# A change to a kernel

A Trainium2 kernel in raw Bass. Each change is traced through the code before it is run; then its result is given, and at the end why.

## The inputs

From the reference program:

~~~python
D_MODEL = 1024
BATCH = 1
SEQ = 256
DEPTH = 1
CHUNK = 128
N_SGU_GROUPS = 8
SGU_WIDTH = D_MODEL
SGU_GROUP_DIM = SGU_WIDTH // N_SGU_GROUPS
N_HEADS = 8
HEAD_DIM = 128
ATTN_WIDTH = N_HEADS * HEAD_DIM
Q_BLOCK = 128
D_FF = -(-8 * D_MODEL // (3 * 256)) * 256
EPS = 1e-6
_IN_SIZES = (SGU_WIDTH, SGU_WIDTH, ATTN_WIDTH, ATTN_WIDTH, ATTN_WIDTH, D_MODEL, D_MODEL, N_HEADS)
IN_WIDTH = sum(_IN_SIZES)
IN_SPLITS = tuple(int(s) for s in np.cumsum(_IN_SIZES)[:-1])
GRID_W = 64
N_MEM = 256
HEAD_DIM_2 = 64
MIX_WIDTH = D_MODEL
POOL_WIDTH = MIX_WIDTH // 4
POOL_WINDOWS = (2, 4, 8, 16)
POOL_GROUP = POOL_WIDTH // len(POOL_WINDOWS)
MLSTM_WIDTH = MIX_WIDTH // 4
MLSTM_HEADS = MLSTM_WIDTH // HEAD_DIM_2
MLSTM_CHUNK = 128
MLSTM_CONV = 5
ATTN_Q_WIDTH = MIX_WIDTH // 2
ATTN_Q_HEADS = ATTN_Q_WIDTH // HEAD_DIM_2
ATTN_KV_HEADS = ATTN_Q_HEADS // 4
ATTN_KV_WIDTH = ATTN_KV_HEADS * HEAD_DIM_2
ROPE_THETA = 10000.0
IN_COLS = sum(IN_SPLITS_2)
CA_HEADS = 4
N_EXPERTS = 16
def setup_inputs(seed=0):
    out = dict(first_inputs(seed))
    for name, value in second_inputs(seed + 1).items():
        if name != "x":
            out[name + "_2"] = value
    return out
def setup_inputs(seed=0):
    import zlib
    import numpy as np
    out = dict(_drawn_inputs(seed))
    spreads = {}
    factors = {'norm_mix_g_2': 2.904,
     'pool_scale_2': 4.181,
     'mlstm_norm_g_2': 6.765,
     'q_norm_g_2': 8.0,
     'k_norm_g_2': 8.0,
     'norm_mem_g_2': 8.0,
     'norm_ffn_g_2': 3.372}
    for name, (base, spread) in spreads.items():
        noise = np.random.default_rng([zlib.crc32(name.encode()), seed]).standard_normal(out[name].shape)
        drawn = base * np.exp(spread * noise) if base else spread * noise
        out[name] = jnp.asarray(drawn.astype(out[name].dtype))
    for name, factor in factors.items():
        out[name] = (out[name] * factor).astype(out[name].dtype)
    return out
~~~

## The kernel

This version passes the check below. Parts that the changes do not touch are left out, as marked.

~~~python
from contextlib import ExitStack
import numpy as np
import concourse.bass as bass
from concourse import mybir
F32 = mybir.dt.float32
F32R = mybir.dt.float32r
ALU = mybir.AluOpType
ACT = mybir.ActivationFunctionType
AX = mybir.AxisListType
P = 128
TOK, D = 256, 1024
TT = TOK // P
KT = D // P
NC = 512
# ... lines 15 to 22 left out
AT_H, AT_KV, AT_D = 8, 2, 64
# ... lines 24 to 26 left out
NE, CAP, EFF = 16, 32, 2048
# ... lines 28 to 32 left out
GU_SLOTS = D // P
DN_SLOTS = EFF // NC
E_SLOTS = GU_SLOTS + DN_SLOTS
BODY = 2
# ... lines 37 to 42 left out
ROW = {}
for _n, _k in VECS:
    ROW[_n] = sum(k for _, k in VECS[:len(ROW)])
NROW = sum(k for _, k in VECS)
# ... lines 47 to 53 stand in the diff
NCONST = sum(k for _, k in CONSTS)
ROUNDED = [("neg_gt", P), ("neg_lt", P), ("sel", H1 * P), ("ident", P)]
RCOL = {}
for _n, _k in ROUNDED:
    RCOL[_n] = sum(k for _, k in ROUNDED[:len(RCOL)])
NROUND = RCOL["ident"]
LO_ROW = 32
PAIR_ROWS = LO_ROW + H1
def constants():
    m, n = np.arange(P)[:, None], np.arange(P)[None, :]
    c = np.zeros((P, NCONST), np.float32)
    r = np.zeros((P, NROUND), np.float32)
    def put(name, a):
        c[:a.shape[0], CCOL[name]:CCOL[name] + a.shape[1]] = a
    r[:, RCOL["neg_gt"]:RCOL["neg_gt"] + P] = np.where(n > m, NEG, 0.0)
    r[:, RCOL["neg_lt"]:RCOL["neg_lt"] + P] = np.where(n < m, NEG, 0.0)
    for row in (0, LO_ROW):
        r[row:row + H1, RCOL["sel"]:RCOL["sel"] + H1 * P] = np.repeat(np.eye(H1), P, axis=1)
    put("ident", (m == n) * 1.0)
    put("anti", (m + n == P - 1) * 1.0)
    put("le", (m <= n) * 1.0)
    put("ones", np.ones((P, P)))
# ... lines 76 to 81 stand in the diff
                          (t % 64).astype(np.float32)[:, None] * inv], axis=1).astype(np.float32)
    for name, f in (("cos", np.cos), ("sin", np.sin)):
        put(name, f(ang).astype(np.float32).reshape(TT, P, 32).transpose(1, 0, 2).reshape(P, TT * 32))
    s = np.arange(TOK)[:, None]
    band = np.zeros((P, 4, TT, TOK), np.float32)
    for g, w in enumerate(POOL_WINDOWS):
        lo, hi = np.clip(t - w // 2, 0, TOK), np.clip(t + w // 2, 0, TOK)
        b = ((s >= lo) & (s < hi)) / (hi - lo).astype(np.float32) - (s == t)
        band[:, g] = b.astype(np.float32).reshape(TT, P, TOK).transpose(1, 0, 2)
    return np.concatenate([c, r], axis=1), band.reshape(P, 4 * TT * TOK)
def build(nc, A, out):
    ctx = ExitStack()
    with ctx:
        def sb(name, width, dt=F32, parts=P):
            return ctx.enter_context(nc.sbuf_tensor(name, [parts, width], dt))
        sems = {}
        def sig(name):
            if name not in sems:
                sems[name] = ctx.enter_context(nc.semaphore(name))
            return sems[name]
        x_res = sb("x_res", TT * D)
        sb_b = sb("sb_b", TT * D)
# ... lines 104 to 110 stand in the diff
        GP = sb("GP", TT * 4 * 8)
        M8 = sb("M8", 8, parts=NE)
        power = sb("power", 20)
        bf_col = sb("bf_col", 1, parts=H1)
        junkA = sb("junkA", NC)
# ... lines 116 to 128 left out
        arena = sb("arena", arena_width)
# ... lines 130 to 134 left out
        xn_b, vs_b = at("xn", TT * D), at("vs", TT * D)
# ... lines 136 to 140 left out
        X = x_res[:, :].rearrange("p (t n) -> p t n", t=TT)
# ... lines 142 to 155 left out
        def C(name, w=P, parts=P, off=0):
            return cst[0:parts, CCOL[name] + off:CCOL[name] + off + w]
        def R(name, w=P, parts=P, off=0):
            return round_r[0:parts, RCOL[name] + off:RCOL[name] + off + w]
        ident = C("ident")
# ... lines 161 to 179 left out
        EX = [sb_b[:, 0:768].rearrange("p (d n) -> p d n", d=2), vs_b[:, 512:1280].rearrange("p (d n) -> p d n", d=2)]
        AM = [big[:, 5160:5928].rearrange("p (d n) -> p d n", d=2), vs_b[:, 1280:2048].rearrange("p (d n) -> p d n", d=2)]
        band = aux[:, 0:2048].rearrange("p (g s t) -> p g s t", g=4, s=TT)
        PD = big[0:64, 0:1024].rearrange("p (g t) -> p g t", g=4)
        RQ = xn_b[:, 0:1280].rearrange("p (t i n) -> p t i n", t=TT, n=P)
# ... lines 185 to 191 left out
        SQ4 = [sb_b[:, 0:D], junkA[:, :], vs_b[:, 0:NC]]
        P3 = vs_b[:, :].rearrange("p (h t k) -> p h t k", h=4, t=TT)
# ... lines 194 to 203 left out
        MEMT = vs_b[:, :].rearrange("p (k n) -> p k n", k=KT)
        SIL = sb_b[:, 0:1024].rearrange("p (b c n) -> p b c n", b=2, c=2)
        HT5 = sb_b[:, :].rearrange("p (k n) -> p k n", k=KT)
        SEL = sb_b[:, 0:TT * NE * CAP].rearrange("p (t n) -> p t n", t=TT)
        GS = vs_b[:, 1024:2048].rearrange("p (t n) -> p t n", t=TT)
        XC = x_res[:, 0:256].rearrange("p (k n) -> p k n", k=KT)
        GSC = x_res[:, 256:512].rearrange("p (t r n) -> p t r n", t=TT, r=4)
        GC = x_res[:, 512:768].rearrange("p (t n) -> p t n", t=TT)
        SL = x_res[:, 768:1280]
        HE = x_res[:, 1280:1792]
# ... lines 214 to 219 stand in the diff
        BN = st[:, 132:156].rearrange("p (t c s) -> p t c s", t=TT, c=2)
        MV = st[:, 156:160].rearrange("p (t s) -> p t s", t=TT)
        ZF = st[:, 160:192]
        GT = xn_b[0:16, 0:TOK]
# ... lines 224 to 227 left out
        RS = st[:, 304:324]
# ... lines 229 to 233 left out
        AFF = st[:, 84:116].rearrange("p (t e) -> p t e", t=TT)
# ... lines 235 to 241 left out
        psA = ctx.enter_context(nc.psum_tensor("psA", [P, 4, NC], F32))
        psB = ctx.enter_context(nc.psum_tensor("psB", [P, 4, NC], F32))
# ... lines 244 to 250 left out
        def k_major(w):
            return w.rearrange("(k p) n -> p k n", p=P)
        n_pieces = [0]
        def add(name, parts, halves=None):
# ... lines 255 to 257 left out
            if halves is None:
# ... lines 259 to 309 left out
        def x_place(n, first):
            if first and n in ONCE:
                return ONCE[n], list(ONCE).index(n)
            m = n - sum(i < n for i in ONCE) if first else n - EXTRA
# ... lines 314 to 317 left out
        def pair_count(e, step, count):
            return count if e is None else e * step + (step + count)
        LAST = NE // BODY - 2
        LAST_SUMS = ((0, 0), (1, 0), (0, 1), (1, 1))
        HALF_LOADED = 16 * (len(ONCE) + 1)
        def is_end(n, e):
            return type(e) is int and n == B_SLOTS - 1
        def expert_signal(n, first):
            return sig("extra_loaded" if first and n in ONCE else f"expert_loaded{x_place(n, first)[0]}")
# ... lines 327 to 331 left out
        TURNS = ("n1", "mg", "n2", "n3", "n4", "n5")
        NORMS = ("n1", "n2", "n3", "n5")
        HALVES = power[:, 0:20].rearrange("p (t h) -> p t h", t=TT)
        MEAN = (RR[:, 0:2], VV[:, 0:2], power[:, 0:2])
        ROOTS = dict(n1=(R1, VV[:, 0:2], power[:, 0:2]), ln=MEAN, post1=MEAN, n2=MEAN, post2=MEAN, n3=MEAN,
                     q2=(RS_T[:, :, 0:AT_H], VV_T[:, :, 0:AT_H], HALVES[:, :, 0:AT_H]),
                     k2=(RS_T[:, :, AT_H:10], VV_T[:, :, AT_H:10], HALVES[:, :, AT_H:10]),
                     ml=(RR[:, 0:8], MLV[:, 0:8], power[:, 0:8]), n4=MEAN, n5=MEAN,
                     last0=(RR[:, 0:1], VV[:, 0:1], power[:, 0:1]), last1=(RR[:, 1:2], VV[:, 1:2], power[:, 1:2]))
        SPLIT_TURNS, TILE_TURNS = TURNS[0:5], TURNS[5:6]
        def turn_no(tag, b, t=1):
            if tag in TILE_TURNS:
                return 4 * len(SPLIT_TURNS) + TILE_TURNS.index(tag) * 8 + 4 * t + b + 1
# ... lines 345 to 350 stand in the diff
                return sig("lo2_ready"), n - first + 1
            return sig("lo_ready"), n + 1 - (last + 1 - first) * (n > last)
        def loaded_no(i):
# ... lines 354 to 358 left out
        def _(sp):
            sp.dma_start(ident, A["consts"][:, 0:P]).then_inc(sig("ident_vecs_loaded"), 16)
            sp.dma_start(VROWS, A["vecs"]).then_inc(sig("ident_vecs_loaded"), 16)
            xsrc = A["x"][0].rearrange("(t p) n -> p t n", p=P)
            for t in range(TT):
                sp.dma_start(X[:, t, :], xsrc[:, t, :]).then_inc(sig(f"x{t}_loaded"), 16)
            names = list(where)
            def load(i):
# ... lines 367 to 372 left out
                for b, (dst, src) in enumerate(plan[i]):
                    sp.dma_start(dst, src).then_inc(sig("first_half_loaded") if i + b == 0 else loaded_sem(i), 16)
            load(0)
            load(1)
            sp.dma_start(WS, A["w_spatial_t"]).then_inc(sig("consts_loaded"), 16)
            sp.dma_start(cst[:, P:NCONST], A["consts"][:, P:NCONST]).then_inc(sig("consts_loaded"), 16)
            for i in range(2, N_DENSE - 1):
                load(i)
                if i == 2:
                    sp.dma_start(ROUND_IN, A["consts"][:, NCONST:NCONST + NROUND]).then_inc(sig("rounded_loaded"), 16)
            def expert_load(n, e=None):
                q, j = divmod(n, E_SLOTS)
                if j < GU_SLOTS:
                    w = A["expert_w_gu_2"][0].rearrange("e k n -> (e k) n")
                    row = pair_count(e, BODY * D, q * D + j * P)
                else:
                    w = A["expert_w_down_2"][0].rearrange("e (r k) n -> (e r) (k n)", k=4)
                    row = pair_count(e, BODY * EFF // 4, q * EFF // 4 + (j - GU_SLOTS) * P)
# ... lines 391 to 396 left out
                sp.dma_start(x_slot[x_place(n, e is None)[0]], src).then_inc(expert_signal(n, e is None), 16)
# ... lines 398 to 428 left out
            for t in range(TT):
                for c in range(2):
                    sl = slice(c * NC, (c + 1) * NC)
                    sp.wait_ge(sig(f"y{t}_ready"), c + 1)
                    sp.dma_start(out[0].rearrange("(t p) n -> p t n", p=P)[:, t, sl], XN[:, t, sl]).then_inc(sig("out_stored"), 16)
            sp.wait_ge(sig("out_stored"), 16 * 2 * TT)
        @block.tensor
        def _(pe):
# ... lines 437 to 442 left out
            def done(ins):
                first = list(where)[used[0]] == next(iter(plain_no))
                used[0] += 1
                ins.then_inc(sig("slot_used"), 1 + X_SLOTS * first)
# ... lines 447 to 449 left out
            def wait_h(tag, k, t=1):
                b = k // 2
                pe.wait_ge(sig("hT_act"), copy_no(tag, b, t))
                if b > 0:
                    pe.wait_ge(sig("hT_dve"), copy_no(tag, b - 1, t))
# ... lines 455 to 489 left out
            def keep_warm(spare, n, src=None):
                for _ in range(n):
                    pe.matmul(spare, ident, C("le", spare.shape[1]) if src is None else src, start=True, stop=True)
# ... lines 493 to 500 left out
            def transposes(tag, src, made=None, tiles=range(KT)):
                for t in range(TT):
                    if tag == "n1":
                        pe.wait_ge(sig(f"x{t}_loaded"), 16)
                    elif made is None:
# ... lines 506 to 508 left out
                    for k in tiles:
                        ins = pe.transpose(psB[:, k // 2, (k % 2) * TOK + t * P:(k % 2) * TOK + (t + 1) * P],
                                           src[:, t, k * P:(k + 1) * P], ident)
                        if t == TT - 1 and k % 2 == 1:
                            ins.then_inc(sig("turned"), 1)
# ... lines 514 to 524 stand in the diff
            keep_warm(psA[:, 1, 0:P], 3, ident)
            transposes("n1", X)
            keep_warm(psA[:, 1, :], 2, X[:, 0, 0:NC])
            pe.wait_ge(sig("cols_ready"), 1)
# ... lines 529 to 534 left out
            for t in range(TT):
                ins = pe.matmul(psB[:, 1, t * P:(t + 1) * P], C("ones"), DG[:, t, :], start=True, stop=True)
# ... lines 537 to 634 left out
            for i in range(0, FFT, 4):
                name = f"down{i // 4}"
                for b in range(len(pieces[name])):
                    ks = range(i + 2 * b, i + 2 * b + 2)
                    pe.wait_ge(sig("hf_ready"), ks[-1] // 2 + 1)
# ... lines 640 to 807 left out
            for t in range(TT):
                for i in range(2):
                    ins = pe.transpose(psB[:, 0, i * TOK + t * P:i * TOK + (t + 1) * P], YM[:, t, i * P:(i + 1) * P], ident)
# ... lines 811 to 816 left out
            for t in range(TT):
                for c in range(2):
                    ins = merged(7, t, c)
                    if t == 0:
                        ins.then_inc(sig("tile_mm"), 1)
# ... lines 822 to 827 stand in the diff
                        wait_x(k)
                        ins = pe.matmul(psA[:, f, 0:TOK], w[:, k, (f % 2) * P:(f % 2 + 1) * P], x[:, k, :],
                                        start=(j == 0 and k == 0), stop=(j == 2 and k == KT - 1))
                ins.then_inc(sig("qc_mm" if f % 2 == 0 else "piece_used"), 1)
# ... lines 832 to 837 left out
            def ca_turn(h):
# ... lines 839 to 841 left out
                for t in range(TT):
                    for k in range(2):
                        ins = pe.transpose(psA[:, 2 + h % 2, k * TOK + t * P:k * TOK + (t + 1) * P],
                                           P3[:, h, t, k * P:(k + 1) * P], ident)
# ... lines 846 to 854 left out
            def ca_out(h):
# ... lines 856 to 865 left out
                for t in range(TT):
                    for c in range(2):
                        for j, (x, w) in enumerate(((OCS[0], w_hi), (OCS[1], w_hi), (OCS[0], w_lo))):
                            ins = pe.matmul(psB[:, 2 * c + t, :], x[:, h, t * P:(t + 1) * P], w[:, h % 2, c * NC:(c + 1) * NC],
                                            start=(h == 0 and j == 0), stop=(h == CA_H - 1 and j == 2))
# ... lines 871 to 877 stand in the diff
            queries(1)
            ca_scores(0)
            queries(2)
# ... lines 881 to 891 left out
            ca_values(2)
            ca_out(1)
            ca_values(3)
# ... lines 895 to 924 stand in the diff
            ins.then_inc(sig("picks_mm"), 1)
            keep_warm(psB[:, 3, 0:P], 1)
            pe.wait_ge(sig("picks_ready"), 2)
            pe.matmul(psB[:, 1, 0:NE], C("le"), MKT[:, 0, :], start=True, stop=True)
            pe.matmul(psB[:, 1, NE:2 * NE], C("ones"), MKT[:, 0, :], start=True, stop=False)
            pe.matmul(psB[:, 1, NE:2 * NE], C("le"), MKT[:, 1, :], start=False, stop=True).then_inc(sig("picks_mm"), 1)
            def gather(c0, bank=3, ks=range(KT)):
                for k in ks:
                    for t in range(TT):
                        ins = pe.matmul(psB[:, bank, TOK + k * CAP:TOK + (k + 1) * CAP], XN[:, t, k * P:(k + 1) * P],
                                        SEL[:, t, c0:c0 + CAP] if type(c0) is int else SEL[:, t, bass.ds(c0, CAP)], start=(t == 0), stop=(t == 1))
                ins.then_inc(sig("e_gathered"), 1)
            keep_warm(psB[:, 3, 0:P], 2)
# ... lines 938 to 944 stand in the diff
                        n = q * E_SLOTS + j
                        s, before = x_place(n, e is None)
                        if half == 0:
                            pe.wait_ge(sig("extra_loaded"), HALF_LOADED)
                            return x_slot[s]
                        pe.wait_ge(expert_signal(n, e is None), pair_count(e, 16 * B_SLOTS // X_SLOTS, 16 * (before + 1)))
                        return x_slot[s]
                    first = e is None and q == 0
# ... lines 953 to 958 stand in the diff
                        for o in range(2):
                            for j in range(4):
                                ins = pe.matmul(psB[32 * j:32 * j + 32, o, :], XC[:, k, :],
                                                w[:, o * EFF + j * NC:o * EFF + (j + 1) * NC],
                                                start=(k == 0), stop=(k == GU_SLOTS - 1), skip_group_check=True)
                        ins.then_inc(sig("slot_used"), 1)
                        if k == 3:
                            if first:
                                pe.wait_ge(sig("e_xc"), PARTS)
                            pe.wait_ge(sig("e_gsc"), pair_count(e, BODY, q + 1))
                            for t in range(TT):
                                ins = pe.matmul(psB[:, 3, t * P:(t + 1) * P], GSC[:, t, :, :].rearrange("p r n -> p (r n)"),
                                                ident, start=True, stop=True)
# ... lines 972 to 974 left out
                    for c in range(4):
                        ins = pe.transpose(psB[:, 3, c * P:(c + 1) * P], HE[:, c * P:(c + 1) * P], ident)
                    ins.then_inc(sig("e_he_tr"), 1)
                    pe.wait_ge(sig("e_hte"), pair_count(e, BODY, q + 1))
                    end = type(e) is int and q == BODY - 1
                    if first:
                        pe.wait_ge(sig("sel_ready"), 2)
                    if not end:
                        gather(pair_count(e, BODY * CAP, (q + 1) * CAP))
                    for j in range(DN_SLOTS):
                        if end and j > 0:
                            keep_warm(psB[:, 3, :], 2)
                        for c2 in range(2):
                            if c2 == 0 or end and j == DN_SLOTS - 1:
                                w = expert_slot(GU_SLOTS + j, c2 if end and j == DN_SLOTS - 1 else None)
                            for n in range(2):
                                for r in range(2):
                                    c = 2 * c2 + r
                                    g = 2 * n + r
                                    ins = pe.matmul(psB[32 * g:32 * g + 32, 2, :], HTE[:, c, 32 * j:32 * j + 32],
                                                    w[:, c * D + n * NC:c * D + (n + 1) * NC],
                                                    start=(j == 0 and c2 == 0), stop=(j == DN_SLOTS - 1 and c2 == 1),
                                                    skip_group_check=True)
                        ins.then_inc(sig("slot_used"), 1)
                    pe.wait_ge(sig("e_dn"), pair_count(e, BODY, q + 1))
                    for n, t in LAST_SUMS:
                        pe.matmul(psA[:, 2 * n + t, :], GC[64 * n:64 * n + 64, t, :], DN[64 * n:64 * n + 64, :],
                                  start=False, stop=True, skip_group_check=True).then_inc(sig("sums"), 1)
            expert_pair()
            with pe.Fori(0, LAST) as e:
                expert_pair(e)
            expert_pair(LAST)
# ... lines 1007 to 1020 stand in the diff
                act.wait_ge(sig(x_ready), i + 2)
                a.activation(junk[i], X[:, t, c0:c0 + n], ACT.Square, accum_out=SS[:, i:i + 1]).then_inc(sig("squares"), 1)
            def split_hi(name, b=None):
                for n, view in pieces[name] if b is None else pieces[name][b:b + 1]:
# ... lines 1025 to 1031 left out
                    a.copy(W_HI[n % 2].rearrange("p (k n) -> p k n", k=view.shape[1]), view).then_inc(sig("hi_ready"), 1)
            def operand_hi(tag, row=None, banks=range(4)):
                for b in banks:
                    act.wait_ge(sig("turned"), turn_no(tag, b))
                    for k in (2 * b, 2 * b + 1):
                        src = psB[:, b, (k % 2) * TOK:(k % 2 + 1) * TOK]
                        scale = 1.0 if row is None else cols[:, row + k:row + k + 1]
                        ins = a.activation(HTS[0][:, k, :], src, ACT.Copy, scale=scale)
# ... lines 1040 to 1044 left out
            square("n1", X[:, 0, :])
# ... lines 1046 to 1050 left out
            def from_pair(c, name, dst, func, signal):
                after_slot(act, f"{name}{c}")
                for t in range(TT):
                    ins = a.activation(dst[:, t, c * NC:(c + 1) * NC], psA[:, 2 * c + t, :], func, scale=R1[:, t:t + 1])
# ... lines 1055 to 1062 left out
            a.copy(R("ident"), ident).then_inc(sig("consts_rounded"), 1)
            act.wait_ge(sig("z1_ready"), 1)
            ze, zl = (xn_b[0:H1, i * TOK:(i + 1) * TOK] for i in (1, 2))
            a.activation(ze, ze, ACT.Exp, scale=-1.0).then_inc(sig("z1_exp"), 1)
            act.wait_ge(sig("z1_exp"), 1)
            a.activation(zl, ze, ACT.Ln, bias=1.0).then_inc(sig("z1_ln"), 1)
# ... lines 1069 to 1080 left out
            def exp1(grp):
                act.wait_ge(sig("nm1_ready"), grp + 1)
                for b in range(4):
                    h = 4 * grp + b
                    for t in range(TT):
                        o, n = t * P, (t + 1) * P
                        ins = a.activation(PB[:, h, o:o + n], psB[:, b, o:o + n], ACT.Exp,
                                           bias=NM[:, 8 * t + h:8 * t + h + 1], accum_out=LS[:, 8 * t + h:8 * t + h + 1])
                    ins.then_inc(sig("p1_exp"), 1)
            def turned1(grp):
                act.wait_ge(sig("pt1_tr"), grp + 1)
                a.copy(PTb[:, :, :], psB[:, :, 0:3 * P]).then_inc(sig("pt1_ready"), 1)
# ... lines 1093 to 1117 left out
            def keep_keys(i, ps):
                a.copy(KmT[:, 2 * i:2 * i + 2, :], ps.rearrange("p (f n) -> p f n", f=2)).then_inc(sig("mk_ready"), 1)
# ... lines 1120 to 1144 left out
            a.copy(Vm, psA[:, 2:4, :]).then_inc(sig("mvm_ready"), 1)
            act.wait_ge(sig("gate_mm"), 1)
            a.copy(GT, psA[0:16, 0, 0:TOK]).then_inc(sig("gates_copied"), 1)
            def taps(b):
                act.wait_ge(sig("piece_used"), pieces["mqk"][b][0] + 1)
                act.wait_ge(sig("cq_zero"), 1)
                a.copy(CQ[:, 2 * b:2 * b + 2, 2:2 + TOK], psA[:, 2 + b, :].rearrange("p (f n) -> p f n", f=2)).then_inc(sig("mqk_ready"), 1)
# ... lines 1152 to 1158 left out
            a.activation(ZE[:, :], ZE[:, :], ACT.Exp, scale=-1.0).then_inc(sig("z2_exp"), 1)
            act.wait_ge(sig("z2_exp"), 1)
            a.activation(ZL[:, :], ZE[:, :], ACT.Ln, bias=1.0).then_inc(sig("z2_ln"), 1)
# ... lines 1162 to 1178 left out
            a.copy(OG, psA[:, 0:2, 256:512]).then_inc(sig("mvo_ready"), 1)
# ... lines 1180 to 1205 left out
            a.copy(QK[:, :, AT_H:AT_H + AT_KV, :], psA[:, 2:4, 0:P].rearrange("p t (h d) -> p t h d", d=AT_D)).then_inc(sig("akvup_ready"), 1)
            a.copy(UP, psA[:, 2:4, 2 * P:4 * P]).then_inc(sig("akvup_ready"), 1)
            a.copy(AV, psA[:, 2:4, P:2 * P]).then_inc(sig("akvup_ready"), 1)
# ... lines 1209 to 1215 left out
            a.copy(KT2, psB[:, 2, 0:TOK]).then_inc(sig("qk2_ready"), 1)
# ... lines 1217 to 1221 left out
            def at_exp(i):
                for g in range(AT_KV):
# ... lines 1224 to 1227 left out
                    for t in range(TT):
                        c = 8 * t + h
                        ins = a.activation(P2[:, 2 * (i % 2) + g, t, :], psB[:, g, t * TOK:(t + 1) * TOK], ACT.Exp,
                                           bias=NM[:, c:c + 1], scale=RS[:, 10 * t + h:10 * t + h + 1], accum_out=LS[:, c:c + 1])
                    ins.then_inc(sig("p2_exp"), 1)
            def at_turned(i):
                for g in range(AT_KV):
# ... lines 1235 to 1237 left out
                    a.copy(PT2[:, g, :, :], psB[:, 2 + g, :].rearrange("p (k q) -> p k q", k=2)).then_inc(sig("pt2_ready"), 1)
            def at_out(i):
                act.wait_ge(sig("pv2_mm"), i + 1)
                a.copy(YT[:, 4 + i, :], psB[:, 2, 0:TOK]).then_inc(sig("yt_ready"), 1)
# ... lines 1242 to 1253 left out
            a.copy(YT[:, 2:4, :], psB[:, 0, :].rearrange("p (f n) -> p f n", f=2)).then_inc(sig("yt_ready"), 1)
# ... lines 1255 to 1260 left out
            def ca_queries(f):
# ... lines 1262 to 1265 left out
                a.copy(QC[:, f, :], psA[:, f, 0:TOK]).then_inc(sig("qc_ready"), 1)
            def ca_exp(h):
                act.wait_ge(sig("nm3_ready"), h + 1)
                for t in range(TT):
                    c = 8 * t + h
                    ins = a.activation(P3[:, h, t, :], psB[:, h, t * TOK:(t + 1) * TOK], ACT.Exp,
                                       bias=NM[:, c:c + 1], scale=RS[:, t:t + 1], accum_out=LS[:, c:c + 1])
                ins.then_inc(sig("p3_exp"), 1)
            def ca_turned(h):
                act.wait_ge(sig("pt3_tr"), h + 1)
                a.copy(PT3[:, h, :, :], psA[:, 2 + h % 2, :].rearrange("p (k q) -> p k q", k=2)).then_inc(sig("pt3_ready"), 1)
            def ca_out(h):
                act.wait_ge(sig("pv3_mm"), h + 1)
                a.copy(OCS[0][:, h, :], psA[:, h % 2, 0:TOK]).then_inc(sig("oc_ready"), 1)
# ... lines 1280 to 1291 left out
            ca_turned(2)
            ca_out(1)
            split_hi("wo", 1)
            ca_turned(3)
# ... lines 1296 to 1308 stand in the diff
                a.activation(XN[:, t, :], X[:, t, :], ACT.Copy, scale=RR[:, t:t + 1]).then_inc(sig("rows_normed"), 1)
            def expert_pair(e=None):
                for q in range(BODY):
                    act.wait_ge(sig("slot_used"), pair_count(e, B_SLOTS, N_PLAIN + q * E_SLOTS + GU_SLOTS))
                    a.activation(SL, psB[:, 0, :], ACT.Silu).then_inc(sig("e_sl"), 1)
                    act.wait_ge(sig("e_he_tr"), pair_count(e, BODY, q + 1))
                    a.copy(HTE, psB[:, 3, :].rearrange("p (c n) -> p c n", c=4)).then_inc(sig("e_hte"), 1)
# ... lines 1316 to 1319 left out
            for i, (c, t) in enumerate(LAST_SUMS):
                act.wait_ge(sig("sums"), 4 * NE - 3 + i + 1)
# ... lines 1322 to 1325 left out
            for c in range(2):
                y = XN[:, 0, c * NC:(c + 1) * NC]
                a.activation(y, y, ACT.Copy, scale=RR[:, 0:1]).then_inc(sig("y0_ready"), 1)
        @block.gpsimd
        def _(pool):
            def root(name):
                dst, src, half = ROOTS[name]
# ... lines 1333 to 1339 stand in the diff
            pool.dma_start(bf_col[:, :], A["b_forget"].rearrange("a h -> h a")).then_inc(sig("small_loaded"), 16)
            pool.dma_start(wf.rearrange("p (k n) -> p k n", k=KT), k_major(w_in)[:, :, W1["f"]:W1["f"] + 8]).then_inc(sig("small_loaded"), 16)
# ... lines 1342 to 1348 stand in the diff
            pool.dma_start(gain[:, 0:D], A["ffn_post_g"].to_broadcast([P, D])).then_inc(sig("gain_loaded"), 16)
            pool.wait_ge(sig("mix_mm"), TT)
            pool.dma_start(MEMT, k_major(A["mem_t"])).then_inc(sig("mem_loaded"), 16)
# ... lines 1352 to 1354 left out
            pool.dma_start(aux[:, 0:2048], A["band"]).then_inc(sig("band_loaded"), 16)
            def split_lo(name, b=None):
                for n, view in pieces[name] if b is None else pieces[name][b:b + 1]:
# ... lines 1358 to 1366 left out
            pool.dma_start(gain[:, 0:D], A["final_norm_g_2"].rearrange("(a n) -> a n", a=1).to_broadcast([P, D])).then_inc(sig("gain_loaded"), 16)
            for name in ("n5", "last0", "last1"):
                root(name)
        @block.vector
        def _(dve):
            v = nc.vector
            chain = [0]
            def link(ins):
                chain[0] += 1
                ins.then_inc(sig("dve_chain"), 1)
                dve.wait_ge(sig("dve_chain"), chain[0])
# ... lines 1378 to 1380 left out
            def norm_rows(tag):
                link(v.tensor_tensor_reduce(XN[:, 1, :], X[:, 1, :], X[:, 1, :], 1.0, 0.0, ALU.mult, ALU.add, SS[:, 1:2]))
                dve.wait_ge(sig("squares"), NORMS.index(tag) + 1)
                root(v.tensor_scalar(VV[:, 0:2], SS[:, 0:2], 1.0 / D, EPS, ALU.mult, ALU.add), tag)
                for t in range(TT):
                    v.tensor_scalar(XN[:, t, :], X[:, t, :], RR[:, t:t + 1], None, ALU.mult).then_inc(sig("rows_normed"), 1)
# ... lines 1387 to 1420 left out
            v.tensor_copy(cols[:, :], psA[:, 0, 0:NROW]).then_inc(sig("cols_ready"), 1)
# ... lines 1422 to 1431 left out
            for t in range(TT):
                v.tensor_scalar(DG[:, t, :], ident, R1[:, t:t + 1], None, ALU.mult).then_inc(sig("rows_normed"), 1)
            split_lo("vs1")
            dve.wait_ge(sig("consts_loaded"), 16 * 2)
            v.tensor_tensor(WT, WS,
                            C("le").rearrange("p (a t) -> p a t", a=1).to_broadcast([P, H1, P]), ALU.mult).then_inc(sig("wT_ready"), 1)
            dve.wait_ge(sig("small_loaded"), 16 * 6)
# ... lines 1439 to 1459 left out
            for t in range(TT):
                link(v.scalar_tensor_tensor(VS[:, t, :], VS[:, t, :], MV[:, t, 0:1], gain[:, 0:D], ALU.subtract, ALU.mult))
                v.tensor_scalar(VS[:, t, :], VS[:, t, :], RR[:, t:t + 1], None, ALU.mult).then_inc(sig("vln_ready"), 1)
# ... lines 1463 to 1481 left out
            for c in range(2):
                dve.wait_ge(sig("ya_mix"), TT)
                dve.wait_ge(sig("ga_sig"), c + 1)
                sl = slice(c * NC, (c + 1) * NC)
                v.tensor_tensor(YA[:, :, sl], YA[:, :, sl], SG[:, :, sl], ALU.mult).then_inc(sig("yag_ready"), 1)
# ... lines 1487 to 1507 left out
            def gated(grp):
# ... lines 1509 to 1517 left out
                sl = slice(grp * NC, (grp + 1) * NC)
                v.tensor_tensor(YA[:, :, sl], YA[:, :, sl], SG[:, :, sl], ALU.add).then_inc(sig("yb_ready"), 1)
# ... lines 1520 to 1548 left out
                link(v.tensor_copy(hi, hid))
                v.tensor_tensor(lo, hid, hi.bitcast(F32), ALU.subtract).then_inc(sig("hf_ready"), 1)
            for i in range(4, FFT, 4):
                split_lo(f"down{i // 4}")
# ... lines 1553 to 1559 stand in the diff
            v.memset(CQ[:, :, 0:2], 0.0)
            v.memset(CQ[:, :, 2 + TOK:4 + TOK], 0.0).then_inc(sig("cq_zero"), 1)
            v.memset(VM[:, :, :, ML_D:ML_D + 1], 1.0)
            dve.wait_ge(sig("gates_turned"), 1)
# ... lines 1564 to 1569 left out
            for d in range(2):
                h4 = slice(4 * d, 4 * d + 4)
# ... lines 1572 to 1575 left out
            def conv(b):
                dve.wait_ge(sig("first_tap"), b + 1)
                for j in range(1, CONV):
                    for c in (2 * b, 2 * b + 1):
                        r = ROW["mlstm_conv_w_2"] + j * 4 + c
                        ins = v.scalar_tensor_tensor(QM[:, c, :], CQ[:, c, j:j + TOK], cols[:, r:r + 1], QM[:, c, :], ALU.mult, ALU.add)
# ... lines 1582 to 1677 left out
            for t in range(TT):
                ks = RQ[:, t, 4, :].rearrange("p (h d) -> p h d", d=AT_D)
# ... lines 1680 to 1682 left out
            def row_max(name, h, bank):
# ... lines 1684 to 1686 left out
                scale = RS.rearrange("p (t h) -> p t h", t=TT)[:, :, h] if name == "s2" else RS[:, 0:2]
                v.tensor_tensor(nm, mx, scale, ALU.mult).then_inc(sig("nm2_ready" if name == "s2" else "nm3_ready"), 1)
# ... lines 1689 to 1698 left out
            def ml_out(step):
                if step == 0:
# ... lines 1701 to 1708 left out
                    link(v.reciprocal(RR[:, 0:16], MLV))
                elif step == 1:
                    link(v.tensor_tensor(OM16[:, :, 0:64], OM16[:, :, 0:64],
                                         RR[:, 0:16].rearrange("p (a o) -> p a o", o=1).to_broadcast([P, 16, 64]), ALU.mult))
# ... lines 1713 to 1717 left out
                elif step == 3:
                    link(v.tensor_reduce(MLV[:, 0:8], sq, AX.X, ALU.add))
                    v.tensor_scalar(MLV[:, 0:8], MLV[:, 0:8], 1.0 / ML_D, EPS, ALU.mult, ALU.add).then_inc(sig("mean_ready"), 1)
                elif step == 4:
                    dve.wait_ge(sig("root_ready"), list(ROOTS).index("ml") + 1)
                    link(v.tensor_tensor(ey, ey, RR[:, 0:8].rearrange("p (a o) -> p a o", o=1).to_broadcast([P, 8, 64]), ALU.mult))
# ... lines 1724 to 1730 left out
                ml_out(i)
                for g in range(AT_KV):
                    over_sum("p2", i + 4 * g, 2 * i + g + 1, P2[:, 2 * (i % 2) + g])
            ml_out(4)
            split_lo("wq")
# ... lines 1736 to 1744 stand in the diff
                root(v.tensor_scalar(VV[:, 0:2], SS[:, 0:2], 1.0 / D, EPS, ALU.mult, ALU.add), tag)
            for t in range(TT):
                for c in range(2):
                    if t == 0:
# ... lines 1749 to 1751 left out
                    sl = slice(c * NC, (c + 1) * NC)
                    v.tensor_tensor(X[:, t, sl], X[:, t, sl], psA[:, 2 * c + t, :], ALU.add).then_inc(sig("x3_ready"), 1)
            operand_lo("n4", ROW["norm_mem_g_2"], dst=HT4)
            residual_root("n4")
            link(v.tensor_scalar(RS[:, 0:2], RR[:, 0:2], P ** -0.5, None, ALU.mult))
# ... lines 1757 to 1778 left out
            for t in range(TT):
                for c in range(2):
                    if 2 * t + c < 3:
                        dve.wait_ge(sig("tile_mm"), 2 + 2 * t + c + 1)
                    else:
                        after_slot(dve, "wo")
                    sl = slice(c * NC, (c + 1) * NC)
# ... lines 1786 to 1794 stand in the diff
            v.tensor_tensor(AFF, AFF, T_a[:, 4:6].rearrange("p (t a) -> p t a", a=1).to_broadcast([P, TT, NE]), ALU.mult).then_inc(sig("aff_ready"), 1)
            dve.wait_ge(sig("aff_tr"), 1)
            src = psB[0:NE, 1, 0:TOK]
            for r in range(CAP // 8):
                link(v.max(M8[:, :], src))
                ins = v.match_replace(TKW, M8[:, :], src, -1.0)
                if r < CAP // 8 - 1:
# ... lines 1802 to 1805 left out
            v.tensor_scalar(MKT.rearrange("p t e -> p (t e)"), psB[:, 2, 0:2 * NE], 0.0, None, ALU.is_lt).then_inc(sig("picks_ready"), 1)
            dve.wait_ge(sig("picks_ready"), 2)
            dve.wait_ge(sig("picks_mm"), 2)
            link(v.tensor_tensor(POST.rearrange("p t e -> p (t e)"), psB[:, 1, 0:2 * NE], MKT.rearrange("p t e -> p (t e)"), ALU.mult))
            def select(t0, t1, e0, e1):
                n = (t1 - t0) * (e1 - e0)
                se = SEL[:, t0:t1, e0 * CAP:e1 * CAP].rearrange("p t (e s) -> p (t e) s", s=CAP)
                return v.tensor_tensor(se, POST[:, t0:t1, e0:e1].rearrange("p t (e a) -> p (t e) a", a=1).to_broadcast([P, n, CAP]),
                                       C("iota", CAP).rearrange("p (a s) -> p a s", a=1).to_broadcast([P, n, CAP]), ALU.is_equal)
            select(0, TT, 0, 1).then_inc(sig("sel_ready"), 1)
            ffn_g = cols[:, ROW["norm_ffn_g_2"]:ROW["norm_ffn_g_2"] + KT].rearrange("p (k a) -> p k a", a=1)
            def next_tokens(count, bank=3, ks=slice(0, KT)):
                dve.wait_ge(sig("e_gathered"), count)
                n = ks.stop - ks.start
                return v.tensor_tensor(XC[:, ks, :], psB[:, bank, TOK + ks.start * CAP:TOK + ks.stop * CAP].rearrange("p (k n) -> p k n", k=n),
                                       ffn_g[:, ks, :].to_broadcast([P, n, CAP]), ALU.mult)
            next_tokens(1, 3, slice(0, 2)).then_inc(sig("e_xc"), 1)
            next_tokens(2, 2, slice(2, 4)).then_inc(sig("e_xc"), 1)
            select(0, 1, 1, NE)
            select(1, 2, 1, NE).then_inc(sig("sel_ready"), 1)
            next_tokens(PARTS, 3, slice(4, KT)).then_inc(sig("e_xc"), 1)
            dve.wait_ge(sig("sel_ready"), 2)
            for t in range(TT):
                se = SEL[:, t, 0:NE * CAP].rearrange("p (e s) -> p e s", s=CAP)
                ge = GS[:, t, :].rearrange("p (e s) -> p e s", s=CAP)
                link(v.tensor_tensor(ge, se, AFF[:, t, :].rearrange("p (e a) -> p e a", a=1).to_broadcast([P, NE, CAP]), ALU.mult))
# ... lines 1832 to 1853 left out
            for i, (c, t) in enumerate(LAST_SUMS):
# ... lines 1855 to 1858 left out
                sl = slice(c * NC, (c + 1) * NC)
# ... lines 1860 to 1864 left out
            for c in range(2):
                y = XN[:, 1, c * NC:(c + 1) * NC]
                v.tensor_scalar(y, y, RR[:, 1:2], None, ALU.mult).then_inc(sig("y1_ready"), 1)
# ... lines 1868 to 1891 left out
~~~

## The check

Each version is built for the chip and then run in the instruction-level simulator with its race detector on. The run must end, and the outputs must be finite and agree with the reference within bounds. A version can fail by a data race, a semaphore race, a deadlock, NaN or inf, wrong values, a read of memory that it has not written, or a refusal by the build. The simulator fills memory that was never written with NaN and refuses most reads of bytes that still belong to an earlier tile.

## Change 1, to the kernel above

~~~diff
--- before.py
+++ after.py
@@ -47,7 +47,7 @@
 BROWS = [("mlstm_gate_b_2", 16), ("mlstm_norm_g_2", 256), ("q_norm_g_2", 64), ("k_norm_g_2", 64)]
 NBROW = sum(k for _, k in BROWS)
 CONSTS = [("ident", P), ("anti", P), ("le", P), ("ones", P), ("le_rev", P), ("ones2", P),
-          ("iota", CAP), ("cos", TT * 32), ("sin", TT * 32)]
+          ("iota", CAP), ("fold", NE), ("cos", TT * 32), ("sin", TT * 32)]
 CCOL = {}
 for _n, _k in CONSTS:
     CCOL[_n] = sum(k for _, k in CONSTS[:len(CCOL)])
@@ -76,6 +76,7 @@
     put("le_rev", (m + n >= P - 1) * 1.0)
     put("ones2", np.ones((P, P)))
     put("iota", np.tile(np.arange(1, CAP + 1), (P, 1)))
+    put("fold", (np.arange(P)[:, None] % 32 == np.arange(NE)[None, :]) * 1.0)
     t = np.arange(TOK)
     inv = (np.float32(10000.0) ** (-np.arange(16, dtype=np.float32) / np.float32(16))).astype(np.float32)
     ang = np.concatenate([(t // 64).astype(np.float32)[:, None] * inv,
@@ -104,7 +105,7 @@
         gain = sb("gain", D)
         cst = sb("cst", NCONST)
         cols = sb("cols", NROW)
-        wr2 = sb("wr2", KT * NE)
+        wr2 = sb("wr2", KT * 32)
         pw = sb("pw", 4 * 64, parts=64)
         st = sb("st", 326)
         c_rows = sb("c_rows", TOK, parts=H1)
@@ -214,6 +215,8 @@
         HTE = vs_b[:, 0:512].rearrange("p (c n) -> p c n", c=4)
         DN = vs_b[:, 512:1024]
         TKW = vs_b[0:NE, 1280:1536]
+        LGP = vs_b[:, 0:TOK]
+        WR = wr2[:, :].rearrange("p (k n) -> p k n", k=KT)
         SS, VV, RR, T_a, T_b = st[:, 0:4], st[:, 4:24], st[:, 24:44], st[:, 44:64], st[:, 64:84]
         NM = st[:, 100:116]
         LS = st[:, 116:132]
@@ -345,6 +348,10 @@
             return TURNS.index(tag) * 4 + b + 1
         def copy_no(tag, b, t=1):
             return b // 2 + 1 + TILE_TURNS.index(tag) * 4 + 2 * t
+        def turned_last(t, b):
+            if t == 0:
+                return psB[:, 2 * (b % 2), (b // 2) * TOK:(b // 2 + 1) * TOK]
+            return (psA[:, 1, 0:TOK], psA[:, 3, 0:TOK], psB[:, 1, 0:TOK], psB[:, 3, 0:TOK])[b]
         def lo_signal(n):
             first, last = pieces["mqk"][0][0], pieces["mqk"][-1][0]
             if first <= n <= last:
@@ -514,11 +521,9 @@
             def turn_tile(tag, ps, t, x_ready):
                 for k in range(KT):
                     pe.wait_ge(sig(x_ready), 2 * t + k // (KT // 2) + 1)
-                    if t == 1 and tag in TILE_TURNS:
-                        wait_h(tag, k, 0)
                     ins = pe.transpose(ps[:, k // 2, (k % 2) * TOK + t * P:(k % 2) * TOK + (t + 1) * P],
                                        X[:, t, k * P:(k + 1) * P], ident)
-                    if k % 2 == 1 and (t == 1 or tag in TILE_TURNS):
+                    if k % 2 == 1 and t == 1:
                         ins.then_inc(sig("turned"), 1)
             pe.wait_ge(sig("ident_vecs_loaded"), 16 * 2)
             pe.transpose(psA[:, 0, 0:NROW], VROWS, C("ident", NROW, NROW)).then_inc(sig("cols_tr"), 1)
@@ -822,6 +827,15 @@
                     else:
                         done(ins)
                         turn_tile("n4", psB, c, "x3_ready")
+            def turn_last(t, ks):
+                for k in ks:
+                    ins = pe.transpose(turned_last(t, k // 2)[:, (k % 2) * P:(k % 2 + 1) * P], X[:, t, k * P:(k + 1) * P], ident)
+                    if k % 2 == 1:
+                        ins.then_inc(sig("turned"), 1)
+            def residual_sum(c, t, half):
+                sl = slice(half * TOK, (half + 1) * TOK)
+                return pe.matmul(psA[:, 2 * c + t, sl], ident, X[:, t, c * NC + sl.start:c * NC + sl.stop], start=True, stop=True,
+                                 skip_group_check=True)
             def queries(f):
                 for j, x, w, wait_x in passes("wq", f // 2, HT4, "n4" if f == 0 else None, count=(f % 2 == 0)):
                     for k in range(KT):
@@ -871,7 +885,8 @@
                         if h == CA_H - 1 and 2 * t + c < 3:
                             ins.then_inc(sig("tile_mm"), 1)
                         if h == CA_H - 1 and t == 1 and c == 0:
-                            turn_tile("n5", psA, 0, "x4_ready")
+                            pe.wait_ge(sig("x4_ready"), 2)
+                            turn_last(0, range(KT))
                 if h % 2 == 1:
                     ins.then_inc(sig("piece_used"), 1)
             queries(0)
@@ -895,30 +910,35 @@
             ca_out(2)
             ca_out(3)
             assert used[0] == N_DENSE
+            pe.wait_ge(sig("x4_ready"), 3)
+            turn_last(1, range(0, KT // 2))
+            residual_sum(0, 0, 0)
+            pe.wait_ge(sig("x4_ready"), 4)
+            turn_last(1, range(KT // 2, KT))
+            residual_sum(0, 0, 1)
             pe.wait_ge(sig("wr_ready"), 1)
-            def router(t):
-                for k in range(KT):
-                    wait_h("n5", k, t)
-                    ins = pe.matmul(psB[:, 0, t * NE:(t + 1) * NE], HT5[:, k, t * P:(t + 1) * P],
-                                    wr2[:, k * NE:(k + 1) * NE], start=(k == 0), stop=(k == KT - 1))
-                return ins
-            router(0)
-            turn_tile("n5", psA, 1, "x4_ready")
-            ins = router(1)
+            for k in range(KT):
+                wait_h("n5", k, 1)
+                j = k % 4
+                ins = pe.matmul(psB[32 * j:32 * j + 32, 0, 0:TOK], WR[:, k, :], HT5[:, k, :],
+                                start=(k < 4), stop=(k >= 4), skip_group_check=True)
             ins.then_inc(sig("router_mm"), 1)
-            def residual_sum(c, t):
-                return pe.matmul(psA[:, 2 * c + t, :], ident, X[:, t, c * NC:(c + 1) * NC], start=True, stop=True,
-                                 skip_group_check=True)
-            for t in range(TT):
-                residual_sum(1, t)
+            residual_sum(1, 0, 0)
+            pe.wait_ge(sig("lg_ready"), 1)
+            for t in range(TT):
+                ins = pe.matmul(psB[:, 2, t * NE:(t + 1) * NE], LGP[:, t * P:(t + 1) * P], C("fold", NE), start=True, stop=True)
+            ins.then_inc(sig("router_mm"), 1)
+            residual_sum(1, 0, 1)
+            for half in range(2):
+                residual_sum(0, 1, half)
             pe.wait_ge(sig("aff_ready"), 1)
             for t in range(TT):
                 ins = pe.transpose(psB[0:NE, 1, t * P:(t + 1) * P], AFF[:, t, :], ident)
             ins.then_inc(sig("aff_tr"), 1)
-            for t in range(TT):
-                ins = residual_sum(0, t)
+            for half in range(2):
+                ins = residual_sum(1, 1, half)
             ins.then_inc(sig("sums"), 1)
-            keep_warm(psB[:, 3, :], 2)
+            keep_warm(psB[:, 3, :], 3)
             pe.wait_ge(sig("picks_ready"), 1)
             for t in range(TT):
                 ins = pe.transpose(psB[:, 2, t * NE:(t + 1) * NE], TKW[:, t * P:(t + 1) * P], C("ident", NE, NE))
@@ -938,7 +958,7 @@
             pe.wait_ge(sig("rows_normed"), NORMS.index("n5") * TT + TT)
             pe.wait_ge(sig("sel_ready"), 1)
             gather(0, 3, range(0, 2))
-            gather(0, 2, range(2, 4))
+            keep_warm(psB[:, 2, 0:TOK], 1)
             def expert_pair(e=None):
                 for q in range(BODY):
                     def expert_slot(j, half=None):
@@ -953,6 +973,8 @@
                     pe.wait_ge(sig("e_xc"), 1 if first else pair_count(e, BODY, q + PARTS))
                     for k in range(GU_SLOTS):
                         w = expert_slot(k)
+                        if first and k == 1:
+                            gather(0, 2, range(2, 4))
                         if first and k == 2:
                             gather(0, 3, range(4, KT))
                             pe.wait_ge(sig("e_xc"), 2)
@@ -1007,14 +1029,11 @@
         @block.scalar
         def _(act):
             a = nc.scalar
-            def tile_copies(tag, t, dst, row=None):
+            def tile_copies(tag, t, dst):
                 for b in range(0, 4, 2):
                     act.wait_ge(sig("turned"), turn_no(tag, b, t))
-                    for k in (2 * b, 2 * b + 1):
-                        scale = 1.0 if row is None else cols[:, row + k:row + k + 1]
-                        ins = a.activation(dst[:, k, t * P:(t + 1) * P], psA[:, b, (k % 2) * TOK + t * P:(k % 2) * TOK + (t + 1) * P],
-                                           ACT.Copy, scale=scale)
-                    ins.then_inc(sig("hT_act"), 1)
+                    a.copy(dst[:, 2 * b:2 * b + 2, t * P:(t + 1) * P],
+                           turned_last(t, b).rearrange("p (k n) -> p k n", k=2)).then_inc(sig("hT_act"), 1)
             SQ5 = [XN[:, 0, :], XN[:, 1, 0:NC], XN[:, 1, NC:D]]
             def stream_square(x_ready, i, junk):
                 t, c0, n = ((0, 0, D), (1, 0, NC), (1, NC, NC))[i]
@@ -1296,13 +1315,13 @@
             ca_out(2)
             ca_out(3)
             stream_square("x4_ready", 0, SQ5)
+            tile_copies("n5", 0, HT5)
             stream_square("x4_ready", 1, SQ5)
-            tile_copies("n5", 0, HT5)
+            tile_copies("n5", 1, HT5)
             stream_square("x4_ready", 2, SQ5)
-            tile_copies("n5", 1, HT5)
-            act.wait_ge(sig("lg_ready"), 1)
-            for t in range(TT):
-                ins = a.activation(AFF[:, t, :], psB[:, 0, t * NE:(t + 1) * NE], ACT.Exp, bias=T_a[:, t:t + 1], scale=RR[:, t:t + 1],
+            act.wait_ge(sig("lg_ready"), 2)
+            for t in range(TT):
+                ins = a.activation(AFF[:, t, :], psB[:, 2, t * NE:(t + 1) * NE], ACT.Exp, bias=T_a[:, t:t + 1], scale=RR[:, t:t + 1],
                                    accum_out=T_b[:, t:t + 1])
             ins.then_inc(sig("aff_exp"), 1)
             for t in range(TT):
@@ -1333,7 +1352,8 @@
                 pool.wait_ge(sig("mean_ready"), list(ROOTS).index(name) + 1)
                 nc.gpsimd.tensor_tensor(dst, src, half, ALU.pow).then_inc(sig("root_ready"), 1)
             nc.gpsimd.memset(power[:, :], -0.5).then_inc(sig("power_set"), 1)
-            pool.wait_ge(sig("power_set"), 1)
+            nc.gpsimd.memset(wr2[:, :], 0.0).then_inc(sig("power_set"), 1)
+            pool.wait_ge(sig("power_set"), 2)
             root("n1")
             pool.wait_ge(loaded_sem(0), loaded_no(0))
             pool.dma_start(brow, A["rows"].to_broadcast([P, NBROW])).then_inc(sig("small_loaded"), 16)
@@ -1342,7 +1362,7 @@
             pool.dma_start(gain[:, 0:D], A["sgu_norm_g"].to_broadcast([P, D])).then_inc(sig("gain_loaded"), 16)
             pool.dma_start(gain2, A["mix_post_g"].to_broadcast([P, D])).then_inc(sig("gain_loaded"), 16)
             pool.dma_start(wg2.rearrange("p (k n) -> p k n", k=KT), k_major(w_in2)[:, :, W2["gates"]:W2["gates"] + 16]).then_inc(sig("small_loaded"), 16)
-            pool.dma_start(wr2[:, :].rearrange("p (k n) -> p k n", k=KT), k_major(A["router_w_2"][0])).then_inc(sig("small_loaded"), 16)
+            pool.dma_start(WR[:, :, 0:NE], k_major(A["router_w_2"][0])).then_inc(sig("small_loaded"), 16)
             pool.dma_start(pw[:, :].rearrange("p (g n) -> p g n", g=4), A["pool_w_2"][0].rearrange("g c n -> c g n")).then_inc(sig("small_loaded"), 16)
             root("ln")
             pool.wait_ge(sig("vln_ready"), TT)
@@ -1553,7 +1573,7 @@
             post_norm(2, psB, gain[:, 0:D], (DOWN_LAST, DOWN_LAST), 3, "x2_ready")
             norm_rows("n3")
             operand_lo("n3", ROW["norm_mix_g_2"])
-            w = wr2[:, :].rearrange("p (k n) -> p k n", k=KT)
+            w = WR[:, :, 0:NE]
             g = cols[:, ROW["norm_ffn_g_2"]:ROW["norm_ffn_g_2"] + KT]
             v.tensor_tensor(w, w, g.rearrange("p (k a) -> p k a", a=1).to_broadcast([P, KT, NE]), ALU.mult).then_inc(sig("wr_ready"), 1)
             dve.wait_ge(sig("hf_ready"), N_GU)
@@ -1736,9 +1756,8 @@
             def tile_copies(tag, t, dst):
                 for b in range(1, 4, 2):
                     dve.wait_ge(sig("turned"), turn_no(tag, b, t))
-                    for k in (2 * b, 2 * b + 1):
-                        ins = v.tensor_copy(dst[:, k, t * P:(t + 1) * P], psA[:, b, (k % 2) * TOK + t * P:(k % 2) * TOK + (t + 1) * P])
-                    ins.then_inc(sig("hT_dve"), 1)
+                    v.tensor_copy(dst[:, 2 * b:2 * b + 2, t * P:(t + 1) * P],
+                                  turned_last(t, b).rearrange("p (k n) -> p k n", k=2)).then_inc(sig("hT_dve"), 1)
             def residual_root(tag):
                 dve.wait_ge(sig("squares"), 3 + 3 * (tag == "n5") + 3)
                 link(v.tensor_tensor(SS[:, 1:2], SS[:, 1:2], SS[:, 2:3], ALU.add))
@@ -1786,9 +1805,11 @@
                     v.tensor_tensor(X[:, t, sl], X[:, t, sl], psB[:, 2 * c + t, :], ALU.add).then_inc(sig("x4_ready"), 1)
                     if t == 1:
                         tile_copies("n5", c, HT5)
+            dve.wait_ge(sig("router_mm"), 1)
+            v.tensor_copy(LGP, psB[:, 0, 0:TOK]).then_inc(sig("lg_ready"), 1)
             residual_root("n5")
-            dve.wait_ge(sig("router_mm"), 1)
-            link(v.tensor_reduce(T_a[:, 0:2], psB[:, 0, 0:2 * NE].rearrange("p (t e) -> p t e", t=TT), AX.X, ALU.max, negate=True))
+            dve.wait_ge(sig("router_mm"), 2)
+            link(v.tensor_reduce(T_a[:, 0:2], psB[:, 2, 0:2 * NE].rearrange("p (t e) -> p t e", t=TT), AX.X, ALU.max, negate=True))
             v.tensor_tensor(T_a[:, 0:2], T_a[:, 0:2], RR[:, 0:2], ALU.mult).then_inc(sig("lg_ready"), 1)
             dve.wait_ge(sig("aff_exp"), 1)
             link(v.reciprocal(T_a[:, 4:6], T_b[:, 0:2]))
~~~

### Trace

1. Hunks in order.
- `CONSTS` and `constants()` gain `fold`, 16 columns.
- `wr2` widens from 128 to 256 columns. `LGP` is `vs_b[:, 0:256]`; `WR` views `wr2` as (8, 32).
- `turned_last` places the n5 transposes: t=0 in psB banks 0 and 2, t=1 in psA 1, psA 3, psB 1, psB 3.
- `turn_tile` loses its n5 handling, including `wait_h(tag, k, 0)`. `turn_last` and a half-width `residual_sum` appear.
- `ca_out` calls `turn_last(0, ...)`. The router becomes four column tiles in psB bank 0, then a fold matmul into psB bank 2. The residual sums are split into halves.
- The second expert gather moves to k == 1, with a `keep_warm` in its old place.
- ACT and DVE `tile_copies` copy pairs; softmax reads psB bank 2; `lg_ready` counts to 2 and `router_mm` to 2.
- Pool memsets `wr2` and waits `power_set` 2. The router DMA and the gain scaling use `WR[:, :, 0:NE]`.

2. Constants and `wr2`. `fold[p, e]` is 1 where p % 32 == e, and `put` follows `CCOL`. Are the padding columns 16..31 written before use? `memset(wr2[:, :], 0.0)` precedes `pool.wait_ge(sig("power_set"), 2)`, so the later DMA on that queue is ordered after it. DVE then scales and increments `wr_ready`, which PE awaits. Growth is 512 + 64 bytes per partition; the total cannot be formed because the arena lines are left out.

3. `turn_last(0)`: are banks psB 0 and 2 free? PE waits `x4_ready` 2, which follows the DVE adds reading psB 0 (t=0, c=0) and psB 2 (t=0, c=1). They are free. `turned` then goes 21, 22, 23, 24, agreeing with `turn_no` (20 + 4t + b + 1).

4. Can PE write a bank while it is copied out? For t=0, b=0 goes to psB 0 columns 0:256 and b=2 to psB 0 columns 256:512. ACT waits `turned` 21 and copies b=0. PE continues with k=2,3 in bank 2 and k=4,5 in bank 0 with no wait for that copy. DVE has the same shape in bank 2 with b=1 and b=3. The columns differ but the bank is shared; the Trainium skill on PSUM says collisions go by bank and quadrant, not by address. ACT's `stream_square` comes first and may delay its read, but that orders nothing. This is a possible bank conflict, depending on timing and on how the detector counts disjoint columns.

5. t=1: k 0..3 wait `x4_ready` 3 and write psA 1 and 3. Their last readers were the DVE subtraction for head 3's `OCS` and the ACT copy of its `PT3`, needed by the finished ca matmuls. Does DVE block this? Its `tile_copies("n5", 0)` needs `turned` 22 and 24, both issued before the t=1, c=1 matmul. No cycle appears.

6. Router. Quadrant j takes k=j with start and k=j+4 with stop. The clears are per quadrant, so four groups in bank 0 do not disturb each other. `wait_h("n5", 0, 1)` needs `hT_act` 3, so both t=0 ACT copies from bank 0 are done. The last trip, k=7, needs `hT_act` 4 and `hT_dve` 4. All 128 partitions of 0:256 are written, so `LGP` reads no stale bytes.

7. Fold. Output [token, e] is the sum over p of `LGP[p, token] * fold[p, e]`, the sum of the four partials. Bank 2's DVE readers are past by `hT_dve` 4. ACT waits `lg_ready` 2, after the second `router_mm`. `LGP` overlaps `HTE`, but ACT writes `HTE` only after `e_he_tr`, issued later on PE. ACT orders square 0, copies 0, square 1, copies 1, square 2; `residual_root` follows `LGP`. Nothing waits on itself.

8. Gather. `e_gathered` reaches 2 at k == 1 and 3 at k == 2; `e_xc` 2 is awaited before k=2 uses its `XC`. Bank 3 is rewritten only after `e_xc` 1, so the order holds.

9. Residual halves. For (0, 0), PE issues `residual_sum(0, 0, 0)` to psA 0 columns 0:256 and later `residual_sum(0, 0, 1)` to columns 256:512. Both carry `start=True, stop=True`. What do the written bits hold afterwards? The Trainium skill on PSUM says a first matmul clears the bits of the whole 2 KiB bank in the quadrants it writes, not just its own columns. The first half sets bits 0:256; the second clears all 512 and sets 256:512. Data in 0:256 stays, with its bits clear. All 128 partitions are affected, so every quadrant is.

10. Who depends on those bits? The expert sums: `pe.matmul(psA[:, 2 * n + t, :], ..., start=False, stop=True, skip_group_check=True)`. On expert 0, columns 256:512 add onto the residual, while columns 0:256 find clear bits and overwrite it. Experts 1 through 15 then accumulate on that. Banks 1, 2 and 3 repeat it: each has half 0, then half 1, with no restoring write between. The old code used one 512-column start per bank, which left every bit set.

11. Could the residual survive elsewhere? `XC`, `GSC`, `GC`, `SL` and `HE` lie in `x_res[:, 0:1792]`, so most of X is overwritten by the experts; the carrier is psA. The loss covers output columns 0:256 and 512:768 of every token, before the last norm. The dropped term is the whole residual stream, and the last norm's row mean is altered too, so all columns shift. `skip_group_check=True` silences the group check, and the values stay finite.

12. Weighing. The residual loss is certain on every schedule because PE issues the starts in program order. The shared banks in step 4 are a possible conflict that a bank-level detector might report earlier, but depend on timing. The remaining orderings close. The forecast is finite wrong values, with a data race as the second possibility.

Verdict before the run: it gives wrong values (chance of passing: 7 in 100).

### Result

The version failed with a data race.

~~~text
PsumBankConflict: PSUM bank conflict (core 0): Activation READ(psB) and the earlier PE WRITE(psB) both use PSUM bank 4, partitions 0-31, and nothing orders them: the earlier instruction is PE instruction #3203 and engine Activation is only synchronized with PE instructions through #3199.
Prior Instruction I-4253 :  PE Matmult out=[dt.float32@psB_set+384:[[2048, 128], [1, 128]]] in=[dt.float32@cst_set:[[944, 128], [1, 128]], dt.float32@x_res_set+640:[[2048, 128], [1, 128]]] start_tensor_calc=True stop_tensor_calc=True is_transpose=True tile_size=(128, 128) tile_position=(0, 0)  update:S[turned]++1
Current Instruction I-5819 : ACT TensorCopy wait:S[turned]>=21 out=[dt.float32@sb_b_set:[[2048, 128], [256, 2], [1, 128]]] in=[dt.float32@psB_set:[[2048, 128], [1, 256]]]  update:S[hT_act]++1
~~~

## Trying a fix

Step 4 found this: bank 4 is `psB` bank 0, +384 is k=5, and the `turned` 21 wait admits the `b=0` copy early. Both engines must await their t=0 bank's last transpose. Step 9's certain `start=True` loss in `residual_sum` needs mending too.

~~~diff
--- before.py
+++ after.py
@@ -835,5 +835,5 @@
             def residual_sum(c, t, half):
                 sl = slice(half * TOK, (half + 1) * TOK)
-                return pe.matmul(psA[:, 2 * c + t, sl], ident, X[:, t, c * NC + sl.start:c * NC + sl.stop], start=True, stop=True,
+                return pe.matmul(psA[:, 2 * c + t, sl], ident, X[:, t, c * NC + sl.start:c * NC + sl.stop], start=(half == 0), stop=True,
                                  skip_group_check=True)
             def queries(f):
@@ -1032,5 +1032,5 @@
             def tile_copies(tag, t, dst):
                 for b in range(0, 4, 2):
-                    act.wait_ge(sig("turned"), turn_no(tag, b, t))
+                    act.wait_ge(sig("turned"), turn_no(tag, b if t else 2 + b % 2, t))
                     a.copy(dst[:, 2 * b:2 * b + 2, t * P:(t + 1) * P],
                            turned_last(t, b).rearrange("p (k n) -> p k n", k=2)).then_inc(sig("hT_act"), 1)
@@ -1756,5 +1756,5 @@
             def tile_copies(tag, t, dst):
                 for b in range(1, 4, 2):
-                    dve.wait_ge(sig("turned"), turn_no(tag, b, t))
+                    dve.wait_ge(sig("turned"), turn_no(tag, b if t else 2 + b % 2, t))
                     v.tensor_copy(dst[:, 2 * b:2 * b + 2, t * P:(t + 1) * P],
                                   turned_last(t, b).rearrange("p (k n) -> p k n", k=2)).then_inc(sig("hT_dve"), 1)
~~~

At t=0 ACT now waits for `turned` 23 and DVE for 24, the last transposes into their banks; PE issues both without waiting for a copy, so no cycle forms. In each psA bank half 0 clears all bits, and half 1 finds its own clear, overwrites and sets them, so expert sums add everywhere. The counts stay. The remaining risk is a conflict against a left-out line. Chance of passing: 85 in 100.

The patched version passed the check.

The run shows that the check finds no race in the patched version and that its values are right; it was not run on a chip. It cures both faults: real waits order each copy behind its bank's last transpose, and half 1 no longer clears half 0's bits. It gives up the overlap of the first t=0 copy on each engine with the t=0 transposes up to the last one into its bank. The word "must" in the fix is too strict: a wait on PE for the first copy out of a bank, before it writes that bank's other half, would order the pair too. Neither hunk for the waits nor the `start=(half == 0)` hunk was tested alone, so the run proves none singly.

## Why change 1 failed

The rule that decides the case, in the message and in the Trainium skill on PSUM alike, is bank and quadrant, not columns. The old kernel gave each b its own psA bank, and `wait_h(tag, k, 0)` held the t=1 transposes until the t=0 copies were done.

On a chip, overlapping accesses raise `PSUM_COLLISION` and mostly return wrong data, so harm is possible there (not run).

The trace in hindsight. Step 4 found the exact pair of accesses, including DVE's twin in bank 2. Step 12 then went wrong: the shared banks "are a possible conflict that a bank-level detector might report earlier, but depend on timing". It assumed that the detector needs an actual overlap. The close of step 4 hedges in the same way, "depending on timing and on how the detector counts disjoint columns", and neither counts for a detector that tracks waits by bank. Step 4 had already written that `stream_square` "orders nothing", and had cited the bank rule. A missing wait is missing on every schedule, and the ACT copy precedes any comparison of outputs. Step 12 should therefore have ranked the race first.

Steps 9 to 11 describe a second fault. By the Trainium skill on PSUM it is real for the failing version, but no run showed its wrong values: the conflict was reported first, and the patched version mends both at once.

To carry over. When a change packs data for separate reads into one PSUM bank, check that every read and every write of another engine in the same bank and quadrant are ordered by a wait, whatever their columns: either the read waits for the write, or the write waits for the read. Rank a pair that nothing orders as a certain race for a checker that tracks synchronization, whatever the likely timing.
